# A change to a kernel

A Trainium2 kernel in raw Bass. Each change is traced through the code before it is run; then its result is given, and at the end why.

## The inputs

From the reference program:

~~~python
D_MODEL = 2048
BATCH = 1
SEQ = 256
DEPTH = 1
HEAD_DIM = 128
N_HEADS_DIFF = 6
N_HEADS_MOBA = 4
N_HEADS_DIL = 6
N_SELF_HEADS = N_HEADS_DIFF + N_HEADS_MOBA + N_HEADS_DIL
W_DIFF = N_HEADS_DIFF * HEAD_DIM
W_MOBA = N_HEADS_MOBA * HEAD_DIM
W_DIL = N_HEADS_DIL * HEAD_DIM
MIX_WIDTH = W_DIFF + W_MOBA + W_DIL
DIFF_QK_DIM = HEAD_DIM // 2
Q_BLOCK = 128
MOBA_BLOCK = 256
MOBA_TOPK = 3
MOBA_Q_CHUNK = 64
DIL_PAIRS = ((128, 1), (512, 4), (2048, 16))
DIL_BLOCK = 128
N_BUCKETS = 32
REL_MAX_DIST = 2048
N_MEM = 256
N_MEM_HEADS = 4
MEM_WIDTH = N_MEM_HEADS * HEAD_DIM
D_FF = 5632
CONV_WIDTH = 3
NORM_EPS = 1e-6
NEG_INF = -1e30
MIX_WIDTH_2 = D_MODEL
NSA_HEADS = 8
NSA_KV_HEADS = 2
HEAD_DIM_2 = MIX_WIDTH_2 // 2 // NSA_HEADS
NSA_WIDTH = NSA_HEADS * HEAD_DIM_2
GQA_GROUP = NSA_HEADS // NSA_KV_HEADS
KV_WIDTH = NSA_KV_HEADS * HEAD_DIM_2
ROPE_DIM = HEAD_DIM_2 // 4
ROPE_THETA = 500000.0
CMP_LEN = 32
CMP_STRIDE = 16
CMP_HIDDEN = 2 * HEAD_DIM_2
SEL_LEN = 64
def setup_inputs(seed=0):
    out = dict(first_inputs(seed))
    for name, value in second_inputs(seed + 1).items():
        if name != "x":
            out[name + "_2"] = value
    return out
def setup_inputs(seed=0):
    import zlib
    import numpy as np
    out = dict(_drawn_inputs(seed))
    spreads = {}
    factors = {'g_mix': 2.874,
     'diff_subln': 4.049,
     'g_cross': 8.0,
     'g_mem': 8.0,
     'g_ffn': 3.803,
     'conv_b': 8.0,
     'ff1_pre_g_2': 4.503,
     'ff1_post_g_2': 6.37,
     'mix_pre_g_2': 3.498,
     'mix_post_g_2': 13.6,
     'cmp_pos_k_2': 8.0,
     'nsa_gate_b_2': 50.085,
     'conv_b_2': 3.144,
     'rg_b_a_2': 54.164,
     'rg_b_i_2': 40.398,
     'attn_out_g_2': 27.918,
     'rec_out_g_2': 27.885,
     'ff2_pre_g_2': 22.925,
     'ff2_post_g_2': 37.391,
     'ple_pre_g_2': 34.612,
     'ple_post_g_2': 25.516,
     'cmp_pos_v_2': 6.571}
    for name, (base, spread) in spreads.items():
        noise = np.random.default_rng([zlib.crc32(name.encode()), seed]).standard_normal(out[name].shape)
        drawn = base * np.exp(spread * noise) if base else spread * noise
        out[name] = __import__('jax').numpy.asarray(drawn.astype(out[name].dtype))
    for name, factor in factors.items():
        out[name] = (out[name] * factor).astype(out[name].dtype)
    return out
~~~

## The kernel

This version passes the check below. Parts that the changes do not touch are left out, as marked.

~~~python
import math
from contextlib import ExitStack
import numpy as np
import concourse.bass as bass
from concourse import mybir
F32 = mybir.dt.float32
F32R = mybir.dt.float32r
I32 = mybir.dt.int32
ALU = mybir.AluOpType
ACT = mybir.ActivationFunctionType
AX_X = mybir.AxisListType.X
P = 128
T = 256
D = 2048
DC = D // P
FF = 5632
FC = FF // P
NB = 512
# ... lines 19 to 22 left out
SCALE = 128 ** -0.5
DIFF_SCALE = 64 ** -0.5
# ... lines 25 to 32 left out
VEC_AT = {}
# ... lines 34 to 54 left out
HEADS = [0, 1, 2, 3, 4, 5, 10, 11, 12, 13, 14, 15, 6, 7, 8, 9]
START = [1, 5, 9, 13, 17, 21, 41, 43, 46, 48, 51, 53, 57, 59, 62, 64]
LAG = [3 if h < 6 else 2 for h in HEADS]
OUT_AT = [h if h < 6 else ([42, 43, 6, 7][h - 6] if h < 10 else 36 + h - 10) for h in range(16)]
# ... lines 59 to 120 left out
        self.eng, self.sem, self.n, self.reg = eng, sem, 0, 0
# ... lines 122 to 130 left out
        self.first, self.per, self.reg = self.n, per, i * per
# ... lines 132 to 134 left out
def run_blocks(eng, ph, block, chain=None, per=0, peel=0):
# ... lines 136 to 150 left out
def program(nc, a, out):
    with ExitStack() as ctx:
        base = 16512
        at = {}
# ... lines 155 to 168 left out
        X = sb("X", "x", [P, DC, T])
        OPR = sb("OPR", "op", [P, DC, 2, T], F32R)
        OPF = sb("OPF", "op", [P, 8192])
        HR = sb("HR", "h", [P, FC, 2, T], F32R)
        HF = sb("HF", "h", [P, FC * 512])
        HFc = HF[:, :].rearrange("p (c t) -> p c t", t=T)
        vec = sb("vec", "vec", [P, NVEC])
        T1 = sb("T1", "t1", [P, 4, T])
        T2 = sb("T2", "t2", [P, 4, T])
        S = sb("S", "s", [P, 2688])
        RSTD = sb("RSTD", "rstd", [P, T])
        RSTDM = sb("RSTDM", "rstd_mem", [P, T])
        ident = sb("ident", "ident", [P, P])
        ones = sb("ones", "ones", [P, P])
        SM = sb("SM", "sm", [P, 64])
        acc = ctx.enter_context(nc.psum_tensor("acc", [P, 8, 512], F32))
        rtab_dram = nc.dram_tensor("rtab", [16, 512], F32)
        def sem(name):
            return ctx.enter_context(nc.semaphore(name))
# ... lines 188 to 194 left out
        tab_loaded, lam_loaded, mem_loaded = sem("tab_loaded"), sem("lam_loaded"), sem("mem_loaded")
        ssq_src, ssq_done, gp_chain = sem("ssq_src"), sem("ssq_done"), sem("gp_chain")
# ... lines 197 to 202 stand in the diff
        half_mm = sem("half_mm")
        half_t1, half_y, post_sq, first_x = sem("half_t1"), sem("half_y"), sem("post_sq"), sem("first_x")
# ... lines 205 to 234 left out
        r_ps, sp_e, sp_es, r_ix, r_la, r_a, r_w, r_sw, r_gel, r_out = (
            sem("r_ps"), sem("sp_e"), sem("sp_es"), sem("r_ix"), sem("r_la"), sem("r_a"), sem("r_w"), sem("r_sw"), sem("r_gel"),
# ... lines 237 to 242 stand in the diff
        def t1_count(g):
            return g + 1 - (0 if g < 5 else 11 if g < 18 else 12 if g < 76 else 29)
# ... lines 245 to 252 left out
        def last_quarter(name):
            Y = OPF[:, 4096:8192].rearrange("p (c t) -> p c t", t=T)
            return {"final": (X[:, 12:16, :], ssq_src, SRC["final"] + 4),
                    "ff1_post": (Y[:, 12:16, :], acc_free, PH["in_c"]["c0"]),
                    "mix_post": (HFc[:, 12:16, :], wo_done, 4),
                    "ff2_post": (Y[:, 12:16, :], acc_free, PH["ple_gate"]["c0"]),
                    "ple_post": (HFc[:, 32:36, :], y_done, 4)}[name]
        def last_of(ph):
# ... lines 261 to 266 stand in the diff
        P_RAW, P_OP = 2048, 5
        PF = OPF[:, P_RAW:P_RAW + 512].rearrange("p (c t) -> p c t", t=T)
        def v(name, c=0, n=1):
            s = VEC_AT[name] + c
            return vec[:, s:s + n]
        NORMS = ["mix", "mem", "cross", "ffn", "final", "ff1_pre", "ff1_post", "mix_pre",
                 "attn", "rec", "mix_post", "ff2_pre", "ff2_post", "ple_pre", "ple_post"]
        N = {n: i for i, n in enumerate(NORMS)}
        PRE = {n: i for i, n in enumerate(["mix", "cross", "ffn", "ff1_pre", "mix_pre", "ff2_pre", "ple_pre"])}
        POOLED = {n: i for i, n in enumerate(n for n in NORMS if n not in PRE and n not in ("attn", "rec"))}
        OPS = [("mix", 16), ("attn1", 13), ("mem", 16), ("cross", 16), ("catt", 4), ("ffn", 16),
               ("ff1", 16), ("mixp", 16), ("nsa", 16), ("ff2", 16), ("p", 1), ("ple", 16), ("pl", 1)]
        FIRST_X = {n: i for i, n in enumerate(["ff1_pre", "mix_pre", "ff2_pre", "ple_pre"])}
        POSTS = {n: i for i, n in enumerate(["final", "ff1_post", "mix_post", "ff2_post", "ple_post"])}
        UNDER = {"final": "down", "ff1_post": "ff1_down", "mix_post": "wo_r", "ff2_post": "ff2_down", "ple_post": "ple_pl"}
        HALF_T1 = {n: i + 1 for i, n in enumerate(["final", "ff1_post", "ff2_post", "ple_post"])}
        SRC = {n: 4 * i for i, n in enumerate(["ffn", "final", "ff1_pre", "mix_pre", "ff2_pre",
                                               "ple_pre"])}
        XS = {}
        n = 0
        for name, k in OPS:
# ... lines 288 to 310 left out
        NMX, SUM, RZ = 0, 16, 32
# ... lines 312 to 336 left out
        POSF, TURNS, RED = (HF[0:32, NP + T * k:NP + T * (k + 1)] for k in (1, 2, 3))
# ... lines 338 to 359 left out
        def _(sp):
# ... lines 361 to 413 left out
            for s, unit in enumerate(STAGE):
                if s < 8:
                    continue
                if unit[0] == "w":
                    _, _, col, u = unit
                    src = a["w_in_2"][256 * u:256 * u + 256, col:col + NB].rearrange("(k p) n -> p k n", p=P)
                elif unit[0] == "c":
                    src = a[("cmp_k_w1_2", "cmp_v_w1_2")[unit[1]]][512 * unit[2]:512 * unit[2] + 512, :]\
                        .rearrange("(l p) n -> p l n", p=P)
                elif unit[0] == "g":
                    src = a["w_in_2"][1024 * unit[1]:1024 * unit[1] + 1024, 2560:2560 + P].rearrange("(k p) n -> p k n", p=P)
                else:
                    src = a[("rg_w_a_2", "rg_w_i_2")[unit[1]]].rearrange("h i j -> i h j")
# ... lines 427 to 446 left out
        def _(pe):
            def stat(name, src, bank=7, wait=True):
                pe.wait_ge(colsum_ready, N[name] + 1)
                pe.wait_ge(ones_set, 3)
                pe.matmul(acc[:, bank, 0:T], ones[:, :], src, start=True, stop=True).then_inc(stat_ready, 1)
                if wait:
                    pe.wait_ge(var_ready, N[name] + 1)
            colsum = S[:, 1024:1280]
            def keep_busy(name, n):
                x = T1R[:, 0:2, :] if name == "mix_post" else OPR[:, 0, :, :] if name == "ple_post" else HR[:, 0, :, :]
                for _ in range(n):
                    pe.matmul(acc[:, post_bank(name) - 3, :], x[:, 0, 0:P], x, start=True, stop=True)
            def proj_part(c, k, some):
                s = (PH["ple_p"]["u0"] + c) % SLOTS
                x = OPR[:, P_OP + k, :, :]
                for t in some:
                    col = k * NB + t * P
                    dst = acc[:, proj_bank(c) + t // 2, (t % 2) * T:(t % 2) * T + T]
                    w_hi, w_lo = wh[:, s, col:col + P], wl[:, s, col:col + P]
                    pe.matmul(dst, w_hi, x[:, 0, :], start=k == 0 and t % 2 == 0, stop=False, skip_group_check=True)
# ... lines 467 to 476 stand in the diff
                    proj_part(0, 0, range(4))
                    proj_part(0, 1, (0, 1))
                else:
                    keep_busy(name, 12 if name == "ple_post" else 8)
                for h in range(2):
# ... lines 482 to 492 stand in the diff
                    proj_part(1, 1, range(4)).then_inc(units_used, 1)
                    pe.wait_ge(acc_free, last_of(PH[UNDER[name]]) + 1)
                    pe.wait_ge(lo_done, PH["ple_p"]["u0"] + 3)
# ... lines 496 to 503 stand in the diff
                pe.wait_ge(ones_set, 3)
                pe.matmul(acc[:, stat_bank(ph), 0:T], ones[:, :], colsum, start=True, stop=True).then_inc(stat_ready, 1)
            def gemm(name, opr, ready, tiles=4, norm=None, after=None, cross=False, half=None, post=False):
# ... lines 507 to 510 left out
                def block(c, i):
# ... lines 512 to 519 left out
                    for v in range(2 * ph["upc"] if paired else ph["upc"]):
# ... lines 521 to 532 left out
                        def chunk(k, some):
                            x = opr(chunks * u + k)
                            last = u == ph["upc"] - 1 and k == chunks - 1
# ... lines 536 to 970 left out
        def _(act):
# ... lines 972 to 1012 left out
            def take_halves(ph, name):
# ... lines 1014 to 1016 left out
                act.wait_ge(half_mm, POSTS[name] + 1)
                act.activation(T1[:, 0:2, :], acc[:, b:b + 2, T:2 * T], ACT.Copy).then_inc(half_t1, 1)
                act.wait_ge(units_used, ph["u0"] + ph["cbs"] * ph["upc"])
                act.activation(T1[:, 2:4, :], acc[:, b + 2:b + 4, T:2 * T], ACT.Copy).then_inc(t1_full, 1)
            def post_squares(name):
                src, done, count = last_quarter(name)
                act.wait_ge(colsum_ready, N[name] + 1)
                for h in range(2):
                    if h == 0:
                        act.wait_ge(half_y, POSTS[name] + 1)
                    else:
                        act.wait_ge(done, count)
                    act.activation(S[:, 512 * h:512 * (h + 1)], src[:, 2 * h:2 * h + 2, :].rearrange("p c t -> p (c t)"),
                                   ACT.Square).then_inc(post_sq, 1)
            def gemm(name, after=lambda c, i: None, tiles=4, norm=None, post=None):
                ph = PH[name]
                def block(c, i):
# ... lines 1034 to 1048 left out
                    if first:
                        split(ph["u0"] + ph["upc"] + LEAD, 0)
                        std(norm, bank=stat_bank(ph))
                    after(c, i)
                run_blocks(act, ph, block, peel=2 if post else 1 if norm else 0)
            def std(name, width=D, bank=7, factor=1.0):
                act.wait_ge(stat_ready, N[name] + 1)
# ... lines 1056 to 1061 stand in the diff
                act.activation(HFc[:, 20 + 4 * c:24 + 4 * c, :], acc[:, b:b + 2, :].rearrange("p b (x t) -> p (b x) t", t=T),
                               ACT.Copy).then_inc(p_out, 1)
            def prep(src, gain, dst, norm=None, ph=None, sq=None, start=0):
                paired = ph and ph["name"] in PREP_PAIRED
                for c in range(start, DC):
                    if norm == "ple_pre" and c == 2:
                        proj_copy(1)
                        split(ph["u0"] + 1, 0)
                    if norm == "ple_pre" and c == 4:
# ... lines 1071 to 1077 left out
                        act.wait_ge(acc_free, PH["w_out"]["c0"] + c // 4 + 1)
                    elif norm in FIRST_X and c < 3:
                        act.wait_ge(first_x, 3 * FIRST_X[norm] + c + 1)
                    elif norm in SRC and (c % 4 == 0 or c == 3 and norm in FIRST_X):
                        act.wait_ge(ssq_src, SRC[norm] + c // 4 + 1)
                    act.activation(dst(c), src(c), ACT.Copy, scale=v(gain, c)).then_inc(xs_hi, 1)
                    if c == 1 and norm in FIRST_X and norm != "ple_pre":
                        split(ph["u0"] + 3, 0)
                    if paired and c >= 5 and c % 2 == 1:
                        if norm != "ple_pre" or c > 5:
                            split(ph["u0"] + c - 1, 0)
# ... lines 1089 to 1094 left out
            def square(name, g):
                act.activation(sq_at(name, g), X[:, 4 * g:4 * g + 4, :].rearrange("p c t -> p (c t)"), ACT.Square)\
                   .then_inc(sq_done, 1)
            act.wait_ge(vec_loaded, 16)
            for u in range(DC // 2):
                if u % 2 == 0:
                    act.wait_ge(x_in[u // 2], 16)
                for c in (2 * u, 2 * u + 1):
                    act.activation(OPR[:, c, 0, :], X[:, c, :], ACT.Copy, scale=v("g_mix", c)).then_inc(xs_hi, 1)
# ... lines 1104 to 1110 left out
            act.activation(SM[:, LAMS + 2:LAMS + 4], SM[:, LAMS:LAMS + 2], ACT.Exp).then_inc(lam_exp, 1)
# ... lines 1112 to 1119 left out
            def q_rev(p):
# ... lines 1121 to 1129 left out
                act.activation(Qrev[p % 2], HFc[:, QC[h], ::-1], ACT.Copy,
                               scale=DIFF_SCALE if h < 6 else SCALE).then_inc(a_q, 1)
            def exps(m):
# ... lines 1133 to 1136 left out
                act.activation(P_sb[m % 2][:, 0:256], S_sb[m % 2][:, 0:256], ACT.Exp,
                               bias=SM[:, NMX + i:NMX + i + 1], accum_out=SM[:, SUM + i:SUM + i + 1])
                act.activation(P_sb[m % 2][:, 256:384], S_sb[m % 2][:, 256:384], ACT.Exp,
                               bias=SM[:, NMX + i + 1:NMX + i + 2],
# ... lines 1141 to 1146 left out
            def o_hi(p):
                act.wait_ge(a_o, p + 1)
                src = acc[:, 7, 0:T][:, ::-1]
# ... lines 1150 to 1232 left out
            for c in range(4):
                splits(ph, c, 0, 0, 1 if c == 3 else 2)
                if c >= 2:
                    act.wait_ge(ssq_src, SRC["ffn"] + 1)
                    for k in (2 * c - 4, 2 * c - 3):
                        act.activation(OPR[:, k, 0, :], X[:, k, :], ACT.Copy, scale=v("g_ffn", k)).then_inc(xs_hi, 1)
# ... lines 1239 to 1244 left out
            def ff_up(name, f, conv, norm):
                ph = PH[name]
                def silu(j, i, gate, n, between):
                    act.wait_ge(g_pre, i + n)
                    if conv:
                        for t in range(4):
                            act.activation(SIL[:, t, :], gate[:, t, :], ACT.Identity,
                                           scale=vec[:, bass.ds(i * 4 + (VEC_AT["conv_w"] + 2 * FC + 4 * j + t), 1)],
                                           bias=vec[:, bass.ds(i * 4 + (VEC_AT["conv_b"] + 4 * j + t), 1)])\
# ... lines 1254 to 1259 left out
                def high(j, i, n):
                    act.wait_ge(u_mul, i + n)
                    act.activation(HR[:, bass.ds(i * 4 + 4 * j, 4), 0, :], T2[:, :, :], ACT.Copy).then_inc(hid_hi, 1)
# ... lines 1263 to 1282 left out
                pair(1, 0)
                with act.Fori(0, ph["cbs"] // 2 - 2, 1) as i:
# ... lines 1285 to 1295 stand in the diff
            act.dma_start(POS[:, :], a["pos"].partition_broadcast(32)).then_inc(pos_loaded, 16)
            n0, g0 = PH["nsa"]["u0"] - 8, PH["nsa"]["c0"]
# ... lines 1298 to 1300 left out
            std("mix_pre", bank=3)
            split(n0 + 10, 0)
            split(n0 + 11, 0)
            def high_part(c):
                act.wait_ge(cb_f, 2 - c)
                act.activation(windows_at(c, 0), WIN.rearrange("p (l x) -> p l x", x=30), ACT.Copy).then_inc(cb_hi, 1)
# ... lines 1307 to 1309 left out
            def n_exp(h):
# ... lines 1311 to 1313 left out
                for i, (lo, hi) in enumerate(SEG):
                    e = act.activation(nsa_e[h % 2][:, lo:hi], nsa_s[h % 2][:, lo:hi], ACT.Exp,
                                       bias=SM[:, 8 * (h % 2) + i:8 * (h % 2) + i + 1],
                                       accum_out=SM[:, NSUM[h % 2] + i:NSUM[h % 2] + i + 1])
                e.then_inc(n_p, 1)
            def n_copy(h):
# ... lines 1320 to 1324 left out
                act.activation(ptt[:, :, :], acc[:, 4:6, 0:384], ACT.Copy).then_inc(n_pt, 1)
            def n_out(h):
                act.wait_ge(n_o, h + 1)
                act.activation(HFc[:, OF + h, :], acc[:, 6, 0:T], ACT.Copy).then_inc(n_of, 1)
# ... lines 1329 to 1339 left out
            for s in range(8, 84):
# ... lines 1341 to 1365 left out
                if s == 49:
                    act.wait_ge(gb_loaded, 16)
                    act.wait_ge(acc_free, g0 + 5)
                    act.activation(HFc[0:24, ZG, :], HFc[0:24, ZG, :], ACT.Sigmoid,
                                   bias=SM[0:24, 56:57]).then_inc(gt_sig, 1)
# ... lines 1371 to 1376 left out
                if s in CONV0:
                    act.wait_ge(acc_free, g0 + (6 if s < 60 else 7))
                    for k in CONV0[s]:
                        act.activation(XC[:, k, :], HFc[:, ZX + k, :], ACT.Identity,
                                       scale=v("conv_w_2", 24 + k), bias=v("conv_b_2", k)).then_inc(r_c0, 1)
                if s - 1 in TAPS:
# ... lines 1383 to 1385 left out
                    act.activation(XCH[k], XC[:, k, :], ACT.Copy).then_inc(xc_hi, 1)
# ... lines 1387 to 1397 left out
            def rec_hi(c):
                act.activation(OPR[:, c, 0, :], XC[:, c, :], ACT.Copy, scale=v("rec_out_g_2", c)).then_inc(xs_hi, 1)
            ph = PH["wo_a"]
            for n in range(16):
# ... lines 1402 to 1412 left out
                if n == 5:
                    act.wait_ge(r_ix, 1)
                    act.activation(XC, LA, ACT.Tanh, scale=-1.0).then_inc(r_a, 1)
                if n == 6:
                    act.wait_ge(r_a, 2)
                    act.activation(LA, LA, ACT.Exp, scale=2.0).then_inc(r_a, 1)
                if n == 7:
                    act.wait_ge(r_w, 1)
                    act.activation(XC, LA, ACT.Sqrt).then_inc(r_sw, 1)
# ... lines 1422 to 1428 left out
            for n in range(16):
                if n < 15:
                    split(ph["u0"] + n + LEAD, 0)
# ... lines 1432 to 1438 stand in the diff
                if c == 0:
                    act.dma_start(PF, a["p"].rearrange("(c p) t -> p c t", p=P)).then_inc(p_loaded, 16)
                if c == 1:
                    act.wait_ge(p_loaded, 16)
                    act.activation(OPR[:, P_OP:P_OP + 2, 0, :], PF, ACT.Copy).then_inc(xs_hi, 1)
            gemm("ff2_down", early_p, post="ff2_post")
# ... lines 1445 to 1451 stand in the diff
            act.activation(HR[:, 8:10, 0, :], HF[:, 12288:12800].rearrange("p (c t) -> p c t", t=T),
                           ACT.Copy).then_inc(xs_hi, 1)
# ... lines 1454 to 1456 left out
            def scale_y(g):
                act.wait_ge(y_done, g + 1)
                for c in range(4 * g, 4 * g + 4):
                    ins = act.activation(YG[:, c, :], HFc[:, 20 + c, :], ACT.Copy, scale=v("ple_post_g_2", c))
                ins.then_inc(y_scaled, 1)
# ... lines 1462 to 1478 left out
            take(gb, 1, 0)
            take_halves(PH["ple_pl"], "ple_post")
# ... lines 1481 to 1487 stand in the diff
        def _(dve):
            chain = Chain(dve, dve_chain)
            def bc(ap2, n):
                return ap2.rearrange("p (x t) -> p x t", x=1).to_broadcast([ap2.shape[0], n, T])
# ... lines 1492 to 1506 left out
            def collect_half(ph, name, h, dst, done):
# ... lines 1508 to 1513 left out
                dve.tensor_tensor(dst, acc[:, b:b + 2, 0:T], T1[:, 2 * h:2 * h + 2, :], ALU.add).then_inc(done, 1)
# ... lines 1515 to 1521 left out
            def gemm(name, evac, norm=None, post=None):
                ph = PH[name]
                def block(c, i):
# ... lines 1525 to 1529 left out
                    else:
                        if post and c == 3:
                            last = ph["upc"] - 1
# ... lines 1533 to 1554 left out
            def scaled(first, rstd, before, tiles=4, done=proj_out):
                def evac(ph, c, i, norm=None):
                    dve.wait_ge(done, i * 2 + (before + c))
# ... lines 1558 to 1561 left out
                    dve.tensor_tensor(HFc[:, bass.ds(i * 8 + (first + 4 * c), tiles), :], T2[:, 0:tiles, :],
                                      bc(rstd[:, :], tiles), ALU.mult).then_inc(done, 1)
                return evac
            def residual(norm):
                def evac(ph, c, i, halves=None):
                    dve.wait_ge(ssq_src, i * 2 + (SRC[norm] + c))
                    if halves:
                        for h in range(2):
# ... lines 1570 to 1577 left out
                            dve.tensor_tensor(x, x, t, ALU.add).then_inc(ssq_src if h else half_y, 1)
# ... lines 1579 to 1582 left out
                    dve.tensor_tensor(x, x, T2[:, :, :], ALU.add).then_inc(ssq_src, 1)
                return evac
            def to_y(y, first):
                def evac(ph, c, i, halves=None):
                    if halves:
                        for h in range(2):
                            at = first + 4 * c + 2 * h
# ... lines 1590 to 1594 left out
            def fold(name, last=None):
# ... lines 1596 to 1599 left out
                if last is not None:
                    chain(dve.tensor_tensor(T2[:, :, :], T2[:, :, :], SSQ4, ALU.add))
                    chain(dve.tensor_tensor(S[:, 2048:2560].rearrange("p (c t) -> p c t", t=T), T2[:, 0:2, :],
                                            T2[:, 2:4, :], ALU.add))
                else:
                    chain(dve.tensor_tensor(S[:, 2048:2560], S[:, 0:512], S[:, 512:1024], ALU.add))
                dve.tensor_tensor(S[:, 1024:1280], S[:, 2048:2304], S[:, 2304:2560], ALU.add)\
                   .then_inc(colsum_ready, 1)
            def rstd(name, dst=RSTD):
                n = N[name]
# ... lines 1610 to 1615 stand in the diff
                dve.wait_ge(sq_added, 3 * PRE[name] + g)
            def late_norm(name, unit):
# ... lines 1618 to 1620 left out
                rstd(name)
            def prep(first, src, gain, dst, ph=None, update=None, sq=None, start=0):
                paired = ph and ph["name"] in PREP_PAIRED
                for c in range(start, DC):
                    if ph and not paired and c >= 6 and c % 2 == 0:
# ... lines 1626 to 1632 stand in the diff
                        update(c // 4)
                    dve.wait_ge(xs_hi, first + c + 1)
                    dve.scalar_tensor_tensor(dst[:, c, 1, :], src(c), v(gain, c), dst[:, c, 0, :].bitcast(F32),
                                             ALU.mult, ALU.subtract).then_inc(xs_lo, 1)
                    if c == 1 and sq in FIRST_X:
                        update(0, 2)
                        if sq != "ple_pre":
                            split(ph["u0"] + 3, 0)
                    if c == 2 and sq == "ple_pre":
# ... lines 1642 to 1652 left out
                if ph and not paired:
                    for u in range(DC // 2 - 3, ph["upc"]):
                        split(ph["u0"] + LEAD + u, 0)
                        if sq and u < DC // 2 - 1:
# ... lines 1657 to 1668 stand in the diff
                        dve.wait_ge(done, before + g)
                    for c in range(4 * g, 4 * g + 4):
                        ins = dve.scalar_tensor_tensor(T2[:, c % 4, :], y[:, first + c, :], v(gain, c), RSTD[:, :],
                                                       ALU.mult, ALU.mult)
                        chain.tick(ins)
                    chain.wait()
                    x = X[:, 4 * g:4 * g + 4, :]
                    dve.tensor_tensor(x, x, T2[:, :, :], ALU.add).then_inc(done, 1)
                return update
            dve.memset(SM[:, 60:61], EPS).then_inc(ones_set, 1)
            dve.memset(SM[:, 61:62], 4.0 * EPS).then_inc(ones_set, 1)
            dve.memset(ones[:, :], 1.0).then_inc(ones_set, 1)
# ... lines 1681 to 1701 left out
            dve.tensor_reduce(SM[:, LAMS:LAMS + 2], prod, AX_X, ALU.add).then_inc(lam_sum, 1)
# ... lines 1703 to 1725 left out
            def normalize(p):
                if p >= 1:
                    dve.wait_ge(a_tp, p)
                for n, m in enumerate(maps_of[p]):
# ... lines 1730 to 1734 left out
                    if n == 0:
                        chain.tick(dve.tensor_scalar(Pn[:, 0:256], e[:, 0:256], r[:, 0:1], None, ALU.mult))
                        ins = dve.tensor_scalar(Pn[:, 256:384], e[:, 256:384], r[:, 1:2], None, ALU.mult)
# ... lines 1738 to 1865 left out
            def ff_up(name, f, conv, norm):
# ... lines 1867 to 1885 left out
                def first_pair():
                    n = 11 * f + 1
                    collect_pair(ph, norm, [T2[:, :, :], G[:, :, :]])
                    dve.tensor_tensor(T2[:, :, :], T2[:, :, :], bc(RSTD[:, :], 4), ALU.mult).then_inc(g_pre, 1)
# ... lines 1890 to 1898 left out
                def pair(j, i):
# ... lines 1900 to 1905 left out
                    dve.tensor_tensor(G[:, :, :], T2[:, :, :], bc(RSTD[:, :], 4), ALU.mult).then_inc(g_pre, 1)
# ... lines 1907 to 1912 left out
                    chain(dve.tensor_tensor(G[:, :, :], SIL[:, :, :], bc(RSTD[:, :], 4), ALU.mult))
# ... lines 1914 to 1920 left out
                    pair(2, i)
                chain.leave(ph["cbs"] // 2 - 2)
# ... lines 1923 to 1933 stand in the diff
                        ins.then_inc(first_x, 1)
                    else:
                        chain.tick(ins)
# ... lines 1937 to 1945 stand in the diff
            collect(PH["in_c"], 0, 0, T2[:, :, :])
            rstd("mix_pre")
            collected(PH["in_c"], 0, 0)
            dve.tensor_tensor(HFc[:, 8:12, :], T2[:, :, :], bc(RSTD[:, :], 4), ALU.mult).then_inc(proj_out, 1)
# ... lines 1950 to 1954 left out
            sp = [SM[:, k:k + 8] for k in SPC]
            s_ = sp[4]
            def rotary_angles():
# ... lines 1958 to 1963 left out
                src = POSF
                for part in (6.28125, 1.9350051879882812e-3, 2.0 * math.pi - 6.28125 - 1.9350051879882812e-3):
                    chain(dve.scalar_tensor_tensor(RED, TURNS, -part, src, ALU.mult, ALU.add))
                    src = RED
# ... lines 1968 to 1988 left out
            def rotate(j, chunk, bank):
                part = S[0:32, 1600 + 512 * (j % 2):2112 + 512 * (j % 2)].rearrange("p (c t) -> p c t", t=T)
# ... lines 1991 to 1994 left out
                dve.tensor_tensor(part, acc[0:32, bank, :].rearrange("p (c t) -> p c t", t=T),
                                  bc(TRIG[:, 0:T], 2), ALU.mult).then_inc(rope_rd, 1)
                chain(dve.tensor_tensor(x, x, bc(TRIG[:, T:2 * T], 2), ALU.mult))
                dve.wait_ge(rope_rd, j + 1)
                dve.tensor_tensor(x, x, part, ALU.add).then_inc(rope_done, 1)
            def windows(c):
# ... lines 2001 to 2004 left out
                for g in range(2):
                    for half in range(2):
                        z = HFc[:, 8 + 2 * c + g, :].rearrange("p (i r) -> p r i", r=16)[:, :, half:half + NCMP]
                        pos = v(name, 16 * half, 16).rearrange("p (l x) -> p l x", x=1).to_broadcast([P, 16, NCMP])
                        ins = dve.tensor_tensor(blk[:, 16 * half:16 * half + 16, g, :], z, pos, ALU.add)
# ... lines 2010 to 2201 left out
            def wo_r_halves(ph):
                for h in range(2):
                    t, y = T2[:, 2 * h:2 * h + 2, :], HFc[:, 12 + 2 * h:14 + 2 * h, :]
                    if h == 0:
                        dve.wait_ge(half_mm, POSTS["mix_post"] + 1)
# ... lines 2207 to 2216 left out
            for n in range(16):
                if n == 13:
                    early_fold("mix_post")
                if n % 4 == 3:
# ... lines 2221 to 2223 left out
                    else:
                        dve.wait_ge(units_used, ph["u0"] + n + 1)
                        dve.tensor_tensor(T2[:, :, :], shared_tiles(ph["c0"] + c), bc(RSTDM[:, :], 4), ALU.mult)\
# ... lines 2227 to 2229 left out
                        dve.tensor_tensor(y, y, T2[:, :, :], ALU.add).then_inc(wo_done, 1)
                if n < 15:
# ... lines 2232 to 2240 stand in the diff
                plain_y(ph, c, i, halves)
                if c == 1:
                    dve.wait_ge(xs_hi, XS["p"] + 1)
                    dve.tensor_tensor(OPR[:, P_OP:P_OP + 2, 1, :], PF, OPR[:, P_OP:P_OP + 2, 0, :].bitcast(F32),
# ... lines 2245 to 2253 stand in the diff
            def gate(c):
                return HFc[:, 4 * c:4 * c + 4, :]
            def proj(c):
                return HFc[:, 20 + 4 * c:24 + 4 * c, :]
            def apply_rstd(c):
                dve.tensor_tensor(gate(c), gate(c), bc(RSTD[:, :], 4), ALU.mult).then_inc(pg_pre, 1)
# ... lines 2260 to 2286 left out
            for h in range(2):
                t = T2[:, 2 * h:2 * h + 2, :]
                collect_half(PH["ple_pl"], "ple_post", h, t, acc_free if h else half_c)
                if h == 0:
                    dve.wait_ge(pg_sig, 4)
                    dve.wait_ge(half_c, 3)
                else:
# ... lines 2294 to 2306 stand in the diff
            chain = Chain(gp, gp_chain)
            ssq = S[:, 0:1024].rearrange("p (c t) -> p c t", t=T)
            sq = S[:, 1024:2048].rearrange("p (c t) -> p c t", t=T)
            def squares(name, groups, ready, first, step=1):
                n = N[name]
                if n >= 1:
                    gp.wait_ge(var_ready, n)
                for g, src in enumerate(groups):
                    gp.wait_ge(ready, first + step * g)
                    if g == 0:
                        ins = gp.tensor_tensor(ssq, src, src, ALU.mult)
                    else:
                        chain(gp.tensor_tensor(sq, src, src, ALU.mult))
                        ins = gp.tensor_tensor(ssq, ssq, sq, ALU.add)
                    if g + 1 < len(groups):
                        chain(ins)
                ins.then_inc(ssq_done, 1)
            def four(t, first=0, n=4):
                return [t[:, first + 4 * g:first + 4 * g + 4, :] for g in range(n)]
            Y = OPF[:, 4096:8192].rearrange("p (c t) -> p c t", t=T)
# ... lines 2327 to 2361 left out
~~~

## The check

Each version is built for the chip and then run in the instruction-level simulator with its race detector on. The run must end, and the outputs must be finite and agree with the reference within bounds. A version can fail by a data race, a semaphore race, a deadlock, NaN or inf, wrong values, a read of memory that it has not written, or a refusal by the build. The simulator fills memory that was never written with NaN and refuses most reads of bytes that still belong to an earlier tile.

## Change 1, to the kernel above

~~~diff
--- before.py
+++ after.py
@@ -197,6 +197,7 @@
         colsum_ready, stat_ready = sem("colsum_ready"), sem("stat_ready")
         sq_done, sq_added = sem("sq_done"), sem("sq_added")
         var_ready, rstd_ready = sem("var_ready"), sem("rstd_ready")
+        root_ready, row_ready = sem("root_ready"), sem("row_ready")
         dve_chain = sem("dve_chain")
         ones_set = sem("ones_set")
         half_c = sem("half_c")
@@ -237,6 +238,7 @@
             sem("r_out"))
         pg_pre, pg_sig = sem("pg_pre"), sem("pg_sig")
         out_done, y_scaled = sem("out_done"), sem("y_scaled")
+        y_part = sem("y_part")
         YG = HFc[:, 52:68, :]
         def bank_of(g):
             return 4 * ((g + 1) % 2) if g < PH["in_c"]["c0"] else 4 * (g % 2)
@@ -261,6 +263,9 @@
             return ph["c0"] + ph["cbs"] - 1
         def post_bank(name):
             return 7 if name == "mix_post" else (bank_of(last_of(PH[UNDER[name]])) + 4) % 8 + 3
+        def row_of(name):
+            return acc[:, post_bank(name), T:2 * T]
+        ROOT, RECIP = SM[:, 58:60], SM[:, 62:64]
         def proj_bank(c):
             last = bank_of(last_of(PH["ff2_down"]))
             return ((last + 4) % 8, last, last + 2)[c]
@@ -467,10 +472,21 @@
                     pe.matmul(dst, w_hi, x[:, 1, :], start=False, stop=False, skip_group_check=True)
                     mm = pe.matmul(dst, w_lo, x[:, 0, :], start=False, stop=k == 1, skip_group_check=True)
                 return mm
+            def token_sums(name, src, first, last):
+                for h in range(2):
+                    mm = pe.matmul(acc[:, post_bank(name), h:h + 1], src[:, P * h:P * h + P], ones[:, 0:1],
+                                   start=first and h == 0, stop=last, skip_group_check=True)
+                return mm
+            def spread(name):
+                pe.wait_ge(root_ready, POSTS[name] + 1)
+                for h in range(2):
+                    mm = pe.matmul(row_of(name)[:, P * h:P * h + P], RECIP[:, h:h + 1].to_broadcast([P, P]), ident[:, :],
+                                   start=h == 0, stop=True, skip_group_check=True)
+                mm.then_inc(row_ready, 1)
             def post_stat(name):
                 pe.wait_ge(colsum_ready, N[name] + 1)
                 pe.wait_ge(acc_free, last_of(PH[UNDER[name]]))
-                pe.matmul(acc[:, post_bank(name), 0:T], ones[:, :], colsum, start=True, stop=False)
+                token_sums(name, colsum, True, False)
                 if name == "ff2_post":
                     pe.wait_ge(xs_lo, XS["p"] + 1)
                     pe.wait_ge(lo_done, PH["ple_p"]["u0"] + 1)
@@ -482,11 +498,14 @@
                     pe.wait_ge(post_sq, 2 * POSTS[name] + h + 1)
                     for k in range(2):
                         at = 512 * h + T * k
-                        mm = pe.matmul(acc[:, post_bank(name), 0:T], ones[:, :], S[:, at:at + T],
-                                       start=False, stop=h == 1 and k == 1)
+                        mm = token_sums(name, S[:, at:at + T], False, h == 1 and k == 1)
                 mm.then_inc(stat_ready, 1)
                 if name == "ff2_post":
                     proj_part(0, 1, (2, 3)).then_inc(units_used, 1)
+                elif name != "ple_post":
+                    keep_busy(name, 2)
+                spread(name)
+                if name == "ff2_post":
                     pe.wait_ge(half_y, POSTS[name] + 1)
                     pe.wait_ge(lo_done, PH["ple_p"]["u0"] + 2)
                     proj_part(1, 0, range(4))
@@ -496,8 +515,7 @@
                     proj_part(2, 0, range(4))
                     proj_part(2, 1, range(4)).then_inc(units_used, 1)
                 elif name != "ple_post":
-                    keep_busy(name, 16 if name == "final" else 20)
-                pe.wait_ge(var_ready, N[name] + 1)
+                    keep_busy(name, 5 if name == "final" else 7)
             def late_stat(norm, ph):
                 pe.wait_ge(acc_free, ph["c0"] + (2 if ph["name"] in PAIRED else 0 if ph["name"] == "ple_gb" else 1))
                 pe.wait_ge(colsum_ready, N[norm] + 1)
@@ -1056,6 +1074,14 @@
                 act.wait_ge(ones_set, 3)
                 act.activation(S[:, 2304:2304 + T], acc[:, bank, 0:T], ACT.Sqrt, scale=1.0 / (width * factor * factor),
                                bias=SM[:, 60:61] if factor == 1.0 else SM[:, 61:62]).then_inc(var_ready, 1)
+            def post_std(name, factor=1.0):
+                act.wait_ge(stat_ready, N[name] + 1)
+                act.wait_ge(ones_set, 3)
+                act.activation(ROOT, acc[:, post_bank(name), 0:2], ACT.Sqrt, scale=1.0 / (D * factor * factor),
+                               bias=SM[:, 60:61] if factor == 1.0 else SM[:, 61:62]).then_inc(var_ready, 1)
+                if name != "ple_post":
+                    act.wait_ge(row_ready, POSTS[name] + 1)
+                    act.activation(RSTD[:, :], row_of(name), ACT.Copy).then_inc(rstd_ready, 1)
             def proj_copy(c):
                 act.wait_ge(units_used, PH["ple_p"]["u0"] + c + 1)
                 b = proj_bank(c)
@@ -1285,11 +1311,11 @@
                     pair(2, i)
             ff_up("up", 0, True, "ffn")
             gemm("down", post="final")
-            std("final", bank=post_bank("final"))
+            post_std("final")
             prep(lambda c: X[:, c, :], "ff1_pre_g_2", lambda c: OPR[:, c, 0, :], "ff1_pre", PH["ff1_up"], "ff1_pre")
             ff_up("ff1_up", 1, False, "ff1_pre")
             gemm("ff1_down", post="ff1_post")
-            std("ff1_post", bank=post_bank("ff1_post"), factor=0.5)
+            post_std("ff1_post", 0.5)
             prep(lambda c: X[:, c, :], "mix_pre_g_2", lambda c: OPR[:, c, 0, :], "mix_pre", PH["in_c"], "mix_pre")
             act.dma_start(HF[0:32, NSW:NSW + 33], a["cst"][0:32, CST_SWAP:CST_SWAP + 33]).then_inc(mask_loaded, 16)
             act.dma_start(HF[:, NT:NT + 444], a["cst"][:, CST_MASK:CST_MASK + 444]).then_inc(mask_loaded, 16)
@@ -1432,7 +1458,7 @@
                 if n == 2:
                     std("rec", 1024)
             post_squares("mix_post")
-            std("mix_post")
+            post_std("mix_post")
             prep(lambda c: X[:, c, :], "ff2_pre_g_2", lambda c: OPR[:, c, 0, :], "ff2_pre", PH["ff2_up"], "ff2_pre")
             ff_up("ff2_up", 2, False, "ff2_pre")
             def early_p(c, i):
@@ -1445,7 +1471,7 @@
             act.dma_start(HF[:, 12288:12800].rearrange("p (c t) -> p c t", t=T),
                           a["p"].rearrange("(c p) t -> p c t", p=P)).then_inc(p_loaded, 16)
             split(PH["ple_gate"]["u0"], 0)
-            std("ff2_post", bank=post_bank("ff2_post"), factor=0.5)
+            post_std("ff2_post", 0.5)
             proj_copy(0)
             prep(lambda c: X[:, c, :], "ple_pre_g_2", lambda c: OPR[:, c, 0, :], "ple_pre", PH["ple_gate"], "ple_pre")
             act.wait_ge(p_loaded, 32)
@@ -1481,7 +1507,7 @@
             sigmoid(3)
             act.activation(SM[:, 62:63], SM[:, 60:61], ACT.Sqrt)
             post_squares("ple_post")
-            std("ple_post", bank=post_bank("ple_post"))
+            post_std("ple_post")
             scale_y(2)
             scale_y(3)
         @block.vector
@@ -1610,6 +1636,10 @@
                 dve.wait_ge(var_ready, n + 1)
                 dve.reciprocal(dst[:, :], S[:, 2304:2304 + T]).then_inc(rstd_ready, 1)
                 dve.wait_ge(rstd_ready, n + 1)
+            def post_rstd(name):
+                dve.wait_ge(var_ready, N[name] + 1)
+                dve.reciprocal(RECIP, ROOT).then_inc(root_ready, 1)
+                dve.wait_ge(row_ready, POSTS[name] + 1)
             def add_square(name, g):
                 dve.wait_ge(sq_done, 4 * PRE[name] + g + 1)
                 dve.tensor_tensor(S[:, 0:1024], S[:, 0:1024], sq_at(name, g), ALU.add).then_inc(sq_added, 1)
@@ -1626,7 +1656,9 @@
                         split(ph["u0"] + LEAD + c // 2 - 3, 0)
                     if update and c == 0:
                         update(0, 0)
-                        update(0, 1)
+                        update(0, 1, 0)
+                    elif update and c == 1:
+                        update(0, 1, 1)
                     elif update and c == 2:
                         update(0, 3)
                     elif update and c % 4 == 0:
@@ -1657,12 +1689,21 @@
                             add_square(sq, u - (DC // 2 - 3) + 1)
             def prep_x(first, gain, ph, sq, update=None, start=0):
                 prep(first, lambda c: X[:, c, :], gain, OPR, ph, update, sq, start)
-            def post_norm(y, first, gain, done, before=0):
-                def update(g, one=None):
+            def post_norm(name, y, first, gain, done, before=0):
+                def update(g, one=None, part=None):
                     if one is not None:
                         t, x = T2[:, one, :], X[:, one, :]
-                        chain(dve.scalar_tensor_tensor(t, y[:, first + one, :], v(gain, one), RSTD[:, :],
-                                                       ALU.mult, ALU.mult))
+                        if one == 1 and part == 0:
+                            dve.wait_ge(rstd_ready, N[name] + 1)
+                        if part != 1:
+                            ins = dve.scalar_tensor_tensor(t, y[:, first + one, :], v(gain, one),
+                                                           RSTD[:, :] if one else row_of(name), ALU.mult, ALU.mult)
+                            if part == 0:
+                                ins.then_inc(y_part, 1)
+                                return
+                            chain(ins)
+                        else:
+                            dve.wait_ge(y_part, POSTS[name])
                         dve.tensor_tensor(x, x, t, ALU.add).then_inc(done if one == 3 else first_x, 1)
                         return
                     if g >= 1:
@@ -1923,11 +1964,15 @@
             Y = OPF[:, 4096:8192].rearrange("p (c t) -> p c t", t=T)
             ff_up("up", 0, True, "ffn")
             gemm("down", residual("final"), post="final")
-            rstd("final")
-            def final_scale(g, one=None):
+            post_rstd("final")
+            def final_scale(g, one=None, part=None):
+                if part == 1:
+                    return
+                if one == 1:
+                    dve.wait_ge(rstd_ready, N["final"] + 1)
                 for c in range(4 * g, 4 * g + 4) if one is None else (one,):
-                    ins = dve.scalar_tensor_tensor(X[:, c, :], X[:, c, :], v("g_final", c), RSTD[:, :],
-                                                   ALU.mult, ALU.mult)
+                    ins = dve.scalar_tensor_tensor(X[:, c, :], X[:, c, :], v("g_final", c),
+                                                   row_of("final") if one == 0 else RSTD[:, :], ALU.mult, ALU.mult)
                     if c % 4 == 3:
                         ins.then_inc(ssq_src, 1)
                     elif one is not None:
@@ -1937,9 +1982,9 @@
             prep_x(XS["ff1"], "ff1_pre_g_2", PH["ff1_up"], "ff1_pre", final_scale)
             ff_up("ff1_up", 1, False, "ff1_pre")
             gemm("ff1_down", to_y(Y, 0), post="ff1_post")
-            rstd("ff1_post")
+            post_rstd("ff1_post")
             prep_x(XS["mixp"], "mix_pre_g_2", PH["in_c"], "mix_pre",
-                   post_norm(Y, 0, "ff1_post_g_2", ssq_src, SRC["mix_pre"]))
+                   post_norm("ff1_post", Y, 0, "ff1_post_g_2", ssq_src, SRC["mix_pre"]))
             n0, g0 = PH["nsa"]["u0"] - 8, PH["nsa"]["c0"]
             split(n0 + 8, 0)
             split(n0 + 9, 0)
@@ -2232,9 +2277,9 @@
                     split(ph["u0"] + n + LEAD, 0)
                 if n == 2:
                     rstd("rec", RSTDM)
-            rstd("mix_post")
+            post_rstd("mix_post")
             prep_x(XS["ff2"], "ff2_pre_g_2", PH["ff2_up"], "ff2_pre",
-                   post_norm(HFc, 0, "mix_post_g_2", ssq_src, SRC["ff2_pre"]))
+                   post_norm("mix_post", HFc, 0, "mix_post_g_2", ssq_src, SRC["ff2_pre"]))
             ff_up("ff2_up", 2, False, "ff2_pre")
             plain_y = to_y(Y, 0)
             def y_and_p(ph, c, i, halves=None):
@@ -2245,9 +2290,9 @@
                                       ALU.subtract).then_inc(xs_lo, 1)
             gemm("ff2_down", y_and_p, post="ff2_post")
             split(PH["ple_gate"]["u0"], 0)
-            rstd("ff2_post")
+            post_rstd("ff2_post")
             prep_x(XS["ple"], "ple_pre_g_2", PH["ple_gate"], "ple_pre",
-                   post_norm(Y, 0, "ff2_post_g_2", ssq_src, SRC["ple_pre"]))
+                   post_norm("ff2_post", Y, 0, "ff2_post_g_2", ssq_src, SRC["ple_pre"]))
             dve.wait_ge(xs_hi, XS["pl"] + 1)
             dve.tensor_tensor(HR[:, 8:10, 1, :], HF[:, 12288:12800].rearrange("p (c t) -> p c t", t=T),
                               HR[:, 8:10, 0, :].bitcast(F32), ALU.subtract).then_inc(xs_lo, 1)
@@ -2294,13 +2339,13 @@
                     collected(PH["ple_pl"], 0, 0)
                 dve.tensor_tensor(HFc[:, 32 + 2 * h:34 + 2 * h, :], t, HFc[:, 12 + 2 * h:14 + 2 * h, :], ALU.mult)\
                    .then_inc(y_done if h else half_y, 1)
-            rstd("ple_post")
+            post_rstd("ple_post")
             for n, (first, last) in enumerate(OUT_GROUPS):
                 k = last - first
                 dve.wait_ge(y_scaled, first // 4 + 1)
                 if n >= 1:
                     dve.wait_ge(out_done, n)
-                chain(dve.tensor_tensor(T2[:, 0:k, :], YG[:, first:last, :], bc(RSTD[:, :], k), ALU.mult))
+                chain(dve.tensor_tensor(T2[:, 0:k, :], YG[:, first:last, :], bc(row_of("ple_post"), k), ALU.mult))
                 dve.tensor_tensor(X[:, first:last, :], X[:, first:last, :], T2[:, 0:k, :], ALU.add).then_inc(out_done, 1)
         @block.gpsimd
         def _(gp):
~~~

### Trace

1. The hunks, in order.
- New semaphores: `root_ready`, `row_ready`, `y_part`.
- `row_of` is columns 256:512 of the post bank. `ROOT` is SM 58:60 and `RECIP` is SM 62:64.
- PE: `token_sums` puts the sums in columns 0 and 1. `spread` writes the row. The dummy matmuls are recounted and the final `var_ready` wait goes.
- ACT: `post_std` replaces five `std` calls and writes `RSTD`, except for `ple_post`.
- DVE: `post_rstd` replaces five `rstd` calls. `prep` splits update 1 over c=0 and c=1. `post_norm` and `final_scale` take the row for chunk 0 and `RSTD` for the rest. The output loop reads the row directly.

2. `token_sums` arithmetic. The stationary operand is `src[:, P*h:P*h+P]`, [128,128], and the moving operand is `ones[:, 0:1]`. The result [128,1] in column h holds, at partition p, the sum over partitions for token 128h+p. There are five sources: colsum, then S at 0, 256, 512 and 768. The old code summed the same five.

3. Do the written bits survive? The first matmul, h=0, has `start=True` and clears the whole bank's bits. The h=1 matmul has start False and meets a clear bit, so it overwrites. The next eight add. Between them `proj_part(0, ...)` for `ff2_post` opens banks last+4 and last+5, while the post bank is last+7. `keep_busy` writes post bank minus 3. No other start touches the bank, so both columns hold full sums at `stat_ready`.

4. `spread`: `RECIP[:, h:h+1].to_broadcast([P, P])` is stationary and `ident` is moving. Output [i,j] is the sum over p of RECIP[p,h]·ident[p,j], which is RECIP[j,h] on every partition i. Columns 128h+j therefore hold the reciprocal for token 128h+j. `start=h == 0` clears bits, and h=1 overwrites on clear bits. All 256 columns are written before `row_ready`, which sits on the last matmul. The skill's tensor page says matmuls complete in program order, so that increment covers both halves. The load of `ident` is in lines left out; it is an old buffer.

5. The handshake. PE increments `stat_ready`; ACT writes ROOT and increments `var_ready`; DVE waits N+1, writes RECIP and increments `root_ready`. PE waits `POSTS+1`, spreads, and increments `row_ready`. DVE and ACT wait `POSTS+1`. `POSTS` runs final 0, ff1_post 1, mix_post 2, ff2_post 3, ple_post 4. Each post norm increments each of the two once, so the values run 1 to 5. No wait points back into the chain.

6. Deadlock in `ff2_post`? PE reaches `spread` after `proj_part(0, 1, (2, 3))` and before the waits on `half_y` and `lo_done` u0+2. ACT's `post_std` precedes `proj_copy(0)`. DVE's `post_rstd` follows the `ple_gate` split. Nothing ahead of `root_ready` needs the later projection parts, so it drains.

7. `rstd_ready` now has two incrementers. The old `rstd` raises it from DVE and `post_std` from ACT. Through `ffn` the count is 4, and ACT makes it 5 for `final` (N=4). DVE waits for 5 in `if one == 1: dve.wait_ge(rstd_ready, N["final"] + 1)` before its own `ff1_pre` increment to 6. The middle case: `rec` makes 10 from DVE, then ACT makes 11 for `mix_post`, behind DVE's RECIP. `ple_post` (N=14) omits the increment, and no printed later wait asks for 15. Each value has one possible source.

8. `y_part`: only `post_norm` raises it: ff1_post to 1, mix_post to 2, ff2_post to 3. `final_scale` does not raise it. The wait is `POSTS[name]`, giving 1, 2, 3. This is not off by one.

9. `prep` with the split update. At c=0 DVE does chunk 0 (product, chain, add, `first_x`), then product 1 from RSTD, then waits `xs_hi` and writes lo 0. At c=1 `update(0, 1, 1)` waits `y_part`, adds, and raises `first_x` to 2, before the wait on `xs_hi` first+2. ACT's c=1 copy needs `first_x` 2, so no cycle arises. `update(0, 2)` follows and gives 3. For `final`, part 1 returns, since `first_x` was already raised in part 0. T2 rows 0 and 1 are distinct. A later group runs unchanged from RSTD.

10. Is the RSTD overwrite ordered? Earlier DVE readers of RSTD precede RECIP on DVE, and ACT's copy lies behind RECIP through `root_ready` and `row_ready`. Later DVE reads follow the wait on `rstd_ready`. Both directions close.

11. SM columns. ACT's dummy `act.activation(SM[:, 62:63], ...)` overlaps RECIP. It follows ACT's `row_ready` wait for `ff2_post`, so PE's previous read is done. The next RECIP write waits on `var_ready`, which ACT raises after the dummy. EPS at 60 and 61 is untouched. Uses of 58, 59 and 63 in left-out lines are not visible.

12. Can the next PE group overwrite the row too early, now that the last wait is gone? Except after `ff1_post`, where `in_c` takes banks 4 to 7 and the row is in bank 3, the next group takes the other four banks, the post bank among them. Its chunk 0 needs `xs_hi`, which ACT raises after its row copy and after `first_x`, itself behind DVE's row read. The operand itself holds PE back. After `ple_post`, no PE write follows in the printed code.

13. Do ACT and DVE collide on the row? After `row_ready`, ACT runs `act.activation(RSTD[:, :], row_of(name), ACT.Copy)` and DVE runs chunk 0 with `row_of(name)` as in1. No semaphore orders the two, and both read the same bank and all quadrants. The Trainium skill's PSUM page warns that on silicon reads by two engines of one bank and quadrant count as a collision, ScalarE with VectorE included. No write takes part, so it is no ordinary data race. The check would have to flag two unordered reads. This remains open and is the main risk. It arises for four norms and not for `ple_post`, where only DVE reads the row.

14. Operand rules. Each DVE instruction has one PSUM tensor input, beside SBUF y, X or YG, and gains are pointer scalars. All outputs to PSUM are fp32 from PE. ROOT and RECIP are [128,2] in SBUF. The zero-step stationary operand is an element step in the free dimension; partitions still come from dim 0. `keep_busy` after `spread` writes post bank minus 3, disjoint from the row being read.

15. Weighing. Values, counts and write ordering close. The riskiest new access is the row in the post bank: against writes, the `xs_hi` dependence of the next group closes it. The read against read of step 13 is the only candidate failure, as a bank conflict, should the detector count reads. The forecast is a pass, with that reserve.

Verdict before the run: it passes the check (chance of passing: 70 in 100).

### Result

The version failed with a data race.

~~~text
PsumBankConflict: PSUM bank conflict (core 0): Activation READ(acc) and the earlier DVE READ(acc) both use PSUM bank 3, partitions 0-31, and nothing orders them: the earlier instruction is DVE instruction #925 and engine Activation is only synchronized with DVE instructions through #924.
Prior Instruction I-22500 : DVE TensorScalarPtr wait:S[row_ready]>=1 out=[dt.float32@X_51_set:[[4096, 128], [1, 256]]] in=[dt.float32@X_51_set:[[4096, 128], [1, 256]], dt.float32@vec_56_set+241:[[529, 128], [1, 1]], dt.float32@acc_set+1792:[[4096, 128], [1, 256]]] op0=AluOpType.mult reverse0=False op1=AluOpType.mult reverse1=False apply_transpose=False is_tensor_scalar_addr=False is_scalar_tensor_tensor=True is_tensor_tensor_scan=False negate_second_output=False  update:S[first_x]++1
Current Instruction I-18998 : ACT Activation wait:S[row_ready]>=1 out=[dt.float32@RSTD_60_set:[[256, 128], [1, 256]]] in=[dt.float32@acc_set+1792:[[4096, 128], [1, 256]], 0, 1, 0] func=ActivationFunctionType.Copy  update:S[rstd_ready]++1
~~~

## Trying a fix

Step 13 found it: in `final`, DVE #925 and the ACT copy into `RSTD` both read `acc_set+1792`, bank 3, after `row_ready>=1`; ACT is ordered only through #924. ACT must wait for chunk 0's `first_x`, which keeps the early row read; the shared line mends all four norms.

~~~diff
--- before.py
+++ after.py
@@ -1082,4 +1082,5 @@
                 if name != "ple_post":
                     act.wait_ge(row_ready, POSTS[name] + 1)
+                    act.wait_ge(first_x, 3 * POSTS[name] + 1)
                     act.activation(RSTD[:, :], row_of(name), ACT.Copy).then_inc(rstd_ready, 1)
             def proj_copy(c):
~~~

`first_x` rises three times per norm, so the waits are 1, 4, 7 and 10. Chunk 0 raises it at or behind its row read, and needs nothing from the ACT copy, so no cycle forms. Chunk 1 waits for `rstd_ready`, so its increment follows the new wait. `ple_post` is untouched. The remaining risk is a fault hidden behind the conflict, such as an SM column used in left-out lines or a later bank conflict. Chance of passing: 82 in 100.

The patched version passed the check.

The run confirms that the wait orders the two row reads and that nothing else in the checked program fails; the patched version was not run on a chip. The patch cures the fault. It gives up the overlap of ACT's copy with DVE's chunk 0; in the three `post_norm` cases the copy also waits for the add behind the product, which is more than the row read needs. No other printed place needs mending.

## Why change 1 failed

The deciding rule is on the Trainium skill's PSUM page: two engines may not access one bank and quadrant at once, reads included. Before the change only ACT's `std` read the bank's sums, and DVE took its reciprocal from S in SBUF.

A chip would be harmed whenever the reads overlap: that page measured ScalarE against VectorE reads raising the error and returning wrong data.

The trace in hindsight. Step 13 found the exact pair and wrote "No semaphore orders the two, and both read the same bank and all quadrants". Its sentence "No write takes part, so it is no ordinary data race" does not clear the pair, because the page cited in that step counts reads against reads as collisions. The false step is step 15, which doubted whether the detector counts reads and forecast a pass against the evidence of step 13; the check counts them and fails the version. The waits in `post_rstd` and `post_std`, both `POSTS[name] + 1` on `row_ready`, already left the two reads unordered.

Step 5 is loose: "DVE and ACT wait `POSTS+1`" is not true of ACT for `ple_post`, which skips both the wait and the copy, as steps 1 and 13 say. These counts hold: ten sum matmuls of which eight add, `rstd_ready` 5 for `final` and 11 for `mix_post`. The patched version passed with them unchanged.

To carry over. When a change lets two different engines access one PSUM bank and quadrant, at whatever columns, check that something orders their accesses, reads against reads included, and count an unordered pair as a bank conflict. A semaphore that both engines wait for does not order them against each other.
